# A change to a kernel

A Trainium2 kernel in raw Bass. Each change is traced through the code before it is run; then its result is given, and at the end why.

## The inputs

From the reference program:

~~~python
D_MODEL = 1024
BATCH = 1
SEQ = 1024
DEPTH = 2
N_MIXERS = 2
GRID_W = 64
N_MEM = 256
MEM_HEADS = 4
MEM_DH = 64
MEM_W = MEM_HEADS * MEM_DH
NA_HEADS = 12
NA_DH = 64
NA_W = NA_HEADS * NA_DH
WIN_H_MAX = 8
WIN_W = 16
ML_HEADS = 4
ML_DH = 192
ML_W = ML_HEADS * ML_DH
CONV_K = 5
CHUNK = 128
MIX_W = NA_W + MEM_W
N_EXPERTS = 16
N_GROUPS = 4
EXPERTS_PER_GROUP = N_EXPERTS // N_GROUPS
TOP_K = 2
D_EXPERT = 512
MOE_BLOCK = 128
ALPHA = (2 * DEPTH) ** 0.25
BETA = (8 * DEPTH) ** -0.25
LN_EPS = 1e-5
PLE_DIM = 256
MIX_WIDTH = D_MODEL
N_EVEN = (DEPTH + 1) // 2
N_ODD = DEPTH // 2
DEEPNORM_ALPHA = (2.0 * DEPTH) ** 0.25
DEEPNORM_BETA = (8.0 * DEPTH) ** -0.25
RMS_EPS = 1e-6
DN_HEADS = 4
DN_DK = 128
DN_DV = 128
DN_WIDTH = DN_HEADS * DN_DV
DN_QKV = 2 * DN_HEADS * DN_DK + DN_WIDTH
DN_AB = 4 * DN_HEADS
DN_CONV = 5
DN_CHUNK = 64
RK_HEADS = 8
RK_HEAD = 64
RK_WIDTH = RK_HEADS * RK_HEAD
RK_DECAY_LORA = 64
RK_ICLR_LORA = 64
RK_GN_EPS = 64e-5
HY_WIDTH = MIX_WIDTH
HY_EMB = 33
def setup_inputs(seed=0):
    out = dict(first_inputs(seed))
    for name, value in second_inputs(seed + 1).items():
        if name != "x":
            out[name + "_2"] = value
    return out
def setup_inputs(seed=0):
    import zlib
    import numpy as np
    out = dict(_drawn_inputs(seed))
    spreads = {}
    factors = {'mem_ln_g': 4.582,
     'mem_ln_b': 4.002,
     'na_rpb': 4.897,
     'ml_conv_b': 2.885,
     'ml_norm_g': 2.966,
     'ml_skip': 5.053,
     'dn_a_log_2': 2.898,
     'dn_norm_2': 64.0,
     'rk_w2_2': 40.085,
     'rk_a0_2': 8.0,
     'rk_a2_2': 3.065,
     'rk_k_k_2': 64.0,
     'rk_k_a_2': 57.161,
     'rk_r_k_2': 3.724,
     'rk_ln_w_2': 64.0,
     'rk_ln_b_2': 64.0,
     'hy_conv_b_2': 8.0,
     'hy_ffn_w1_2': 4.371,
     'hy_ffn_b1_2': 8.0,
     'hy_ffn_w2_2': 4.643,
     'hy_ffn_b2_2': 8.0,
     'hy_ffn_w3_2': 4.418,
     'hy_ffn_b3_2': 8.0,
     'hy_ffn_freq_2': 8.0,
     'hy_ffn_out_2': 4.542,
     'hy_deltas_2': 8.0,
     'ple_norm_2': 4.457,
     'ln_g_2': 4.137,
     'ln_b_2': 4.024}
    for name, (base, spread) in spreads.items():
        noise = np.random.default_rng([zlib.crc32(name.encode()), seed]).standard_normal(out[name].shape)
        drawn = base * np.exp(spread * noise) if base else spread * noise
        out[name] = jnp.asarray(drawn.astype(out[name].dtype))
    for name, factor in factors.items():
        out[name] = (out[name] * factor).astype(out[name].dtype)
    return out
~~~

## The kernel

This version passes the check below. Parts that the changes do not touch are left out, as marked.

~~~python
from contextlib import ExitStack, contextmanager
import numpy as np
import concourse.bass as bass
from concourse import mybir
ALU = mybir.AluOpType
ACT = mybir.ActivationFunctionType
F32 = mybir.dt.float32
I32 = mybir.dt.int32
AX = mybir.AxisListType.X
P = 128
BANK = 512
POOL_SEMS = []
# ... lines 13 to 19 left out
    def sb(self, name, shape, dt=F32):
        return self.ctx.enter_context(self.nc.sbuf_tensor(f"{self.name}_{name}", shape, dt))
# ... lines 22 to 44 left out
def product(nc, name, rhs, w, out, tile=P, unroll=2):
    K, F = w.shape
    N = rhs.shape[2]
# ... lines 48 to 61 left out
        stored = [s.pool_sem(f"stored{b}") for b in bufs]
# ... lines 63 to 106 left out
        self.rhs, self.tiles = rhs, tiles
# ... lines 108 to 111 left out
        self.products, self.kept = s.sem("products"), s.sem("kept")
# ... lines 113 to 145 left out
def project_tm(nc, name, xT, w, out, cblock):
    D, F = w.shape
    T = xT.shape[2]
    KD, NT, NB = D // P, T // P, F // cblock
# ... lines 150 to 155 left out
        w_loaded, products, copied, stored, turns = (s.sem(n) for n in ("w_loaded", "products", "copied", "stored", "turns"))
# ... lines 157 to 187 left out
def memory_keys(nc, mem, g, b, w_kv, ident, mem_kT_out, mem_v_out):
    M, D = mem.shape
    W2 = w_kv.shape[1]
    MT, KD, W = M // P, D // P, W2 // 2
# ... lines 192 to 205 left out
        m_loaded, w_loaded, chain, variances, roots, normed, turned, mT_ready, keys, values, kept, stored = (
            s.sem(n) for n in ("m_loaded", "w_loaded", "chain", "variances", "roots", "normed", "turned", "mT_ready", "keys",
                               "values", "kept", "stored"))
# ... lines 209 to 262 left out
def memory_attention(nc, name, q_rows, mem_kT_in, mem_v_in, ident, out_rows):
    T = q_rows.shape[1]
    DH = 64
    M = mem_kT_in.shape[2]
    SCALE = float(DH) ** -0.5
    steps = [(i, j) for i in range(T // P) for j in range(2)]
    N = len(steps)
# ... lines 270 to 281 left out
        q_loaded, scores, maxima, exps, probs, turned, probs_T, outs, kept, chain, stored = (
            s.sem(n) for n in ("q_loaded", "scores", "maxima", "exps", "probs", "turned", "probs_T", "outs", "kept", "chain", "stored"))
# ... lines 284 to 359 left out
def neighbourhood_attention(nc, hT, v_tm, bias, mask, ident, out_rows):
    T = hT.shape[1]
    DH, GW, WH = 64, 64, 8
    R = T // GW
    W = v_tm.shape[1]
    PAIRS = W // P
# ... lines 366 to 374 left out
    with Stage(nc, "na") as s:
# ... lines 376 to 390 left out
        mask_loaded, biased, scores, maxima, exps, probs, turned, probs_T, outs, kept, chain, stored, passed = (
            s.sem(n) for n in ("mask_loaded", "biased", "scores", "maxima", "exps", "probs", "turned", "probs_T",
                               "outs", "kept", "chain", "stored", "passed"))
        CH = 1 + 3 * R
# ... lines 395 to 509 left out
def project_and_norm(nc, name, mixedT, w, x_tm, alpha, xT, ident, g, b):
    D, F = w.shape
# ... lines 512 to 524 left out
        gb_loaded, products, added, variances, roots, normed, turned, kept, chain = (
            s.sem(n) for n in ("gb_loaded", "products", "added", "variances", "roots", "normed", "turned", "kept", "chain"))
# ... lines 527 to 590 left out
def add_and_norm(nc, name, x_rows, x_tm, place, y_rows, alpha, xT, ident, g, b):
    NT, D = x_tm.shape[1], x_tm.shape[2]
# ... lines 593 to 604 left out
        gb_loaded, used, variances, roots, scales, centred, normed, turned, kept, chain = (
            s.sem(n) for n in ("gb_loaded", "used", "variances", "roots", "scales", "centred", "normed", "turned", "kept", "chain"))
# ... lines 607 to 681 left out
SLOTS = 64
# ... lines 683 to 685 left out
def route(nc, name, xT, x_tm, router_w, router_b, tri, x_rows, tables):
    expert, fresh, place, token, weight = tables
    NT, T = x_tm.shape[1], xT.shape[2]
    KD, E = xT.shape[1], router_w.shape[1]
    G, GS = 4, E // 4
    BIG = 1e30
    NB = expert.shape[1]
    NL = NB // 2
    with Stage(nc, name) as s:
        rw = s.sb("rw", [P, KD, E])
        rb = s.sb("rb", [P, E])
# ... lines 697 to 705 left out
        one = s.sb("one", [P, NT])
# ... lines 707 to 713 left out
        passed = s.sb("passed", [P, NB, E])
# ... lines 715 to 860 left out
def expert_blocks(nc, name, tables, w_gate, w_up, w_down, ident, x_rows, y_rows):
    expert, fresh, place, token, weight = tables
    E, KD, F = w_gate.shape[0], w_gate.shape[1] // P, w_gate.shape[2]
    KF, D = w_down.shape[1] // P, w_down.shape[2]
    NB = expert.shape[1]
# ... lines 866 to 869 left out
    with Stage(nc, name + "e") as s:
# ... lines 871 to 902 left out
        with s.block() as block:
# ... lines 904 to 941 left out
            def _(pe):
                half = [slice(l * SLOTS, (l + 1) * SLOTS) for l in lanes]
# ... lines 944 to 1186 left out
def mlstm_scan(nc, qT, kT, kx, vx, ab, ident, masks, h_out):
# ... lines 1188 to 1190 left out
    U = 2 * HEADS
# ... lines 1192 to 1196 left out
    units = [(d, h) for d in range(2) for h in range(HEADS)]
    with Stage(nc, "ms") as s:
# ... lines 1199 to 1204 left out
        at = s.sb("at", [P, 3, U])
        am = s.sb("am", [P, U, P])
        wt = s.sb("wt", [P, U, P])
        M = s.sb("M", [P, U])
# ... lines 1209 to 1222 left out
        with s.block() as block:
# ... lines 1224 to 1284 left out
            def _(dve):
# ... lines 1286 to 1291 left out
                CH = 25
                with dve.Fori(0, NC) as t:
# ... lines 1294 to 1305 left out
                    for d in range(2):
                        r = slice(d * HEADS, (d + 1) * HEADS)
                        link(dve.tensor_tensor(wt[:, r, :], mk[:, 2 + d:3 + d, :].to_broadcast([P, HEADS, P]), xp[:, r, :], ALU.subtract))
                        last = P - 1 if d == 0 else 0
# ... lines 1310 to 1350 left out
def head_norm_gate(nc, name, h_sum, heads, eps, g, gate_rows, out_rows, ident, ctile, rms, skip=None, xc_rows=None,
# ... lines 1352 to 1357 left out
    with Stage(nc, name) as s:
# ... lines 1359 to 1375 left out
        with s.block() as block:
# ... lines 1377 to 1412 left out
            def _(dve):
# ... lines 1414 to 1416 left out
                for n in range(NT):
                    dve.wait_ge(b_loaded, 16 * n + 16)
                    dve.tensor_tensor(a[:, n, :], a[:, n, :], b[:, n % 2, :], ALU.add).then_inc(summed, 1)
                    dve.wait_ge(summed, n + 1)
# ... lines 1421 to 1468 left out
CK = 64
EXP_HALF = float(np.exp(-0.5))
class UnitInverse:
    PE, ACTS, DVES = 8, 6, 7
    def __init__(self, s, name, G, blk, eye, banks):
        self.G, self.blk, self.eye = G, blk, eye
# ... lines 1475 to 1478 left out
        self.products, self.by_act, self.by_dve, self.passed = (s.sem(f"{name}{n}") for n in ("products", "by_act", "by_dve", "passed"))
    def wide(self, x):
        return x.rearrange("p (a s) -> p a s", a=1).to_broadcast([P, self.G, CK])
    def tensor(self, pe, t, level):
# ... lines 1483 to 1495 left out
        if acts:
            pe.wait_ge(self.by_act, t * self.ACTS + acts)
        pe.wait_ge(self.by_dve, t * self.DVES + dves)
        pe.sem_inc(self.passed, 1)
        if level == 1:
            prod(self.pa, self.DT, self.D)
            last = prod(self.pb, self.D, self.DT)
        elif level == 2:
            prod(self.pa, self.D2T, self.D2)
            prod(self.pb, self.D2, self.D2T)
            last = prod(self.pc, self.D2, self.R)
        elif level == 3:
            prod(self.pa, self.D4T, self.D4)
            last = prod(self.pc, self.D4, self.R)
        elif level == 4:
            last = prod(self.pc, self.D8, self.R)
        elif level == 5:
            turn(self.pa, self.R)
            prod(self.pb, self.R, self.N)
            last = prod(self.pc, self.N, self.R)
        elif level == 6:
            last = prod(self.pa, self.MT, self.M)
        elif level == 7:
            last = prod(self.pc, self.M2, self.Z)
        else:
            last = prod(self.pa, self.Q, self.Z)
        last.then_inc(self.products, 1)
    def scalar(self, act, t, level):
        pairs = {1: ((self.D2, self.pa),), 2: ((self.D4, self.pa), (self.D4T, self.pb)), 3: ((self.D8, self.pa),),
                 5: ((self.M, self.pb), (self.Q, self.pa)), 6: ((self.M2, self.pa),), 8: ((self.inv_T, self.pa),)}[level]
        act.wait_ge(self.products, t * self.PE + level)
        for out, x in pairs:
            c = act.activation(out[:], x, ACT.Copy)
        c.then_inc(self.by_act, 1)
    def vector_start(self, dve, link):
# ... lines 1531 to 1533 left out
        dve.tensor_tensor(self.R[:], self.wide(self.eye[:]), self.DT[:], ALU.subtract).then_inc(self.by_dve, 1)
    def vector(self, dve, t, level, link):
        dve.wait_ge(self.products, t * self.PE + level)
        if level == 1:
            dve.tensor_copy(self.D2T[:], self.pb).then_inc(self.by_dve, 1)
        elif level <= 4:
            dve.wait_ge(self.by_dve, t * self.DVES + level)
            dve.tensor_tensor(self.R[:], self.R[:], self.pc, ALU.add).then_inc(self.by_dve, 1)
        elif level == 5:
            link(dve.tensor_copy(self.MT[:], self.pc))
            dve.tensor_tensor(self.Z[:], self.wide(self.eye[:]), self.MT[:], ALU.subtract).then_inc(self.by_dve, 1)
# ... lines 1545 to 1547 left out
def delta_inputs(nc, xT, w_qkv, w_gate, gate_rows, conv_w, ab, dt_bias, a_log, consts, ident, kqT_out, kx_out, vx_out, gt, etot):
    T = xT.shape[2]
    NT = T // P
    columns = lambda w: list(w.rearrange("(k p) (i f) -> i p k f", p=P, f=P)[i] for i in range(w.shape[1] // P))
    tiles = columns(w_qkv) + columns(w_gate)
    N, NI = len(tiles), w_qkv.shape[1] // P
# ... lines 1554 to 1558 left out
    with Stage(nc, "di") as s:
# ... lines 1560 to 1577 left out
        stored = [s.sem(f"stored{b}") for b in range(3)]
# ... lines 1579 to 1585 left out
        with s.block() as block:
# ... lines 1587 to 1648 left out
            def _(act):
# ... lines 1650 to 1660 left out
                for i in range(N + 2):
# ... lines 1662 to 1674 left out
                    if j in turning:
# ... lines 1676 to 1679 left out
                        act.activation(to[:, n % 2], tp[:], ACT.Copy).then_inc(turned_used, 1)
# ... lines 1681 to 1688 left out
            def _(dve):
# ... lines 1690 to 1709 left out
                dve.tensor_tensor(gt[:, :, 3, :], gv[1], gt[:, :, 0, :], ALU.subtract).then_inc(g4, 1)
# ... lines 1711 to 1735 left out
def rwkv_inputs(nc, xT, w_in, w_gate, gate_rows, mu, w0, a0, k_k, k_a, r_k, w2, a2, consts, resets, f_out, vT_out, bonus_out, pcs):
    W = vT_out.shape[0]
    T = xT.shape[2]
    PAIRS = W // P
    LR = w2.shape[1]
# ... lines 1741 to 1746 left out
    N = GATE + PAIRS
    tiles = [w_v[:, :, 3 * W:3 * W + 2 * LR], w_v[:, :, 3 * W + 2 * LR:3 * W + 3 * LR]]
    tiles += [w_v[:, :, i * W + p * P:i * W + (p + 1) * P] for p in range(PAIRS) for i in range(3)]
    tiles += [gate_v[:, :, p * P:(p + 1) * P] for p in range(PAIRS)]
    with Stage(nc, "ri") as s:
# ... lines 1752 to 1773 left out
        rows = Products(s, xT, tiles)
# ... lines 1775 to 1779 left out
        stored, v_stored, bonus_stored = (s.pool_sem(n) for n in ("stored", "v_stored", "bonus_stored"))
        with s.block() as block:
            @block.sync
            def _(sp):
                rows.load(sp, 0)
                sp.dma_start(m[:, 0:2, :], mu).then_inc(par_loaded, 16)
                for i, ap in enumerate((w0[0], w0[1], a0, k_k, k_a, r_k)):
                    sp.dma_start(par[:, i, :], ap).then_inc(par_loaded, 16)
                rows.load(sp, 1)
                for out_, ap in ((w2s[0:LR, 0, :], w2[0]), (w2s[LR:2 * LR, 0, :], w2[1]), (w2s[0:LR, 1, :], a2)):
# ... lines 1790 to 1846 left out
            def _(act):
                act.wait_ge(padded, 2)
                for n in range(N):
# ... lines 1850 to 1855 left out
                    rows.keep(act, n, x[0:tiles[n].shape[2], n % 3, 1:T + 1])
# ... lines 1857 to 1884 left out
            def _(dve):
# ... lines 1886 to 1893 left out
                def shift(n, out_, tile):
                    r = slice(0, tiles[n].shape[2])
# ... lines 1896 to 1907 left out
                for p in range(PAIRS):
# ... lines 1909 to 1918 left out
                    link(dve.tensor_scalar(k2[:], aap, 1.0, col(4), ALU.subtract, ALU.mult))
# ... lines 1920 to 1922 left out
                    dve.tensor_tensor(sgp[:, 0, :], cum[:, 0, :], sgp[:, 0, :], ALU.subtract).then_inc(cums, 1)
# ... lines 1924 to 1929 left out
                    link(dve.tensor_tensor(after, wide, after, ALU.subtract))
# ... lines 1931 to 1947 left out
def two_scans(nc, qkT, kx, vx, gt, etot, dn_masks, o_out, f, vT, pcs, rk_masks, y_out, eye, blk):
# ... lines 1949 to 1951 left out
    W = vT.shape[0]
    PAIRS = W // P
    U = 2 * PAIRS
    qk_v = qkT.rearrange("(k h p) (n t) -> n p k h t", p=P, h=HEADS, t=CK)
    v_v = vT.rearrange("(i p) (n t) -> n p i t", p=P, t=CK)
    A, B, K, R = range(4)
    with Stage(nc, "sc") as s:
# ... lines 1959 to 1965 left out
        at = s.sb("at", [P, 4, HEADS])
# ... lines 1967 to 1970 left out
        bank = [s.ps(f"p{i}", [P, HEADS * DK]) for i in range(4)]
        narrow = [b[:, 0:HEADS * CK].rearrange("p (h t) -> p h t", h=HEADS) for b in bank[0:3]]
        rows = [b[:].rearrange("p (h c) -> p h c", h=HEADS) for b in bank]
        inv = UnitInverse(s, "inv", HEADS, blk, eye, narrow)
        grp = narrow[0]
        kkp = bank[1][:].rearrange("p (a h t) -> p a h t", a=2, h=HEADS)
        q_out, o_out_ps, wp, s_out = rows[1], rows[2], rows[3], [rows[1], rows[0]]
        rx = [s.sb(f"rx{c}", [P, 2, 4, PAIRS, CK]) for c in range(2)]
# ... lines 1979 to 1986 stand in the diff
        r_loaded = [s.sem(f"r_loaded{c}") for c in range(2)]
        names = ("ready", "mask_loaded", "chain", "cur", "g_rows", "decays", "exps", "kks", "turned", "ks", "L_ready", "e2_ready",
# ... lines 1989 to 1997 stand in the diff
            @block.sync
            def _(sp):
                sp.dma_start(mk[:], dn_masks).then_inc(mask_loaded, 16)
                sp.dma_start(rmk[:], rk_masks).then_inc(mask_loaded, 16)
                def load(c, chunk):
                    for d in range(2):
# ... lines 2004 to 2008 left out
                        sp.dma_start(rv[c][:, d], v_v[n]).then_inc(r_loaded[c], 16)
                        sp.dma_start(kts[c][half[d]], kx.rearrange("(n t) (h c) -> n t h c", t=CK, c=DK)[n]).then_inc(loaded[c], 16)
                        sp.dma_start(vs[c][half[d]], vx.rearrange("(n t) (h c) -> n t h c", t=CK, c=DK)[n]).then_inc(loaded[c], 16)
                def store(chunk):
                    for d in range(2):
                        sp.dma_start(o_out[d].rearrange("(n t) (h c) -> n t h c", t=CK, c=DK)[chunk[d]], o[half[d]]).then_inc(stored, 16)
                def store_y(chunk):
                    for d in range(2):
                        for h in range(2):
                            sp.dma_start(y_out[d].rearrange("(n t) (q h e) -> n t h q e", t=CK, h=2, e=CK)[chunk[d], :, h],
                                         ry[half[h], d * PAIRS:(d + 1) * PAIRS, :]).then_inc(r_stored, 16)
                def turn(t, c, chunk, coming):
                    if coming:
                        sp.wait_ge(r_ys, t)
                        sp.sem_inc(turns, 1)
                        sp.wait_ge(s_ready, t * 2)
                        sp.wait_ge(states, t)
                        sp.sem_inc(turns, 1)
                        load(1 - c, coming)
                    sp.wait_ge(r_y_ready, t + 1)
                    sp.sem_inc(turns, 1)
                    store_y(chunk)
                    sp.wait_ge(o_ready, t + 1)
                    sp.sem_inc(turns, 1)
# ... lines 2033 to 2038 left out
                for c in range(2):
                    t = NC - 2 + c
                    turn(t, c, [t, NC - 1 - t], [t + 1, NC - 2 - t] if c == 0 else None)
                sp.wait_ge(stored, 32 * NC)
# ... lines 2043 to 2105 stand in the diff
                    pe.sem_inc(inv.passed, 1)
                    for h in range(HEADS):
                        for r in half:
                            mm = pe.matmul(grp[r, h, :], at[r, 0, h:h + 1].to_broadcast([CK, CK]), eye[r, :], start=True, stop=True)
                    mm.then_inc(g_rows, 1)
                def keys(t, c, pair):
                    x = xs[c]
                    pe.wait_ge(loaded[c], pair * 128 + 128)
                    for h in range(HEADS):
                        for d, r in enumerate(half):
# ... lines 2116 to 2118 left out
                def keys_of_state(t, c):
                    for h in range(HEADS):
                        for d, r in enumerate(half):
                            mm = pe.matmul(wp[r, h, :], xs[c][:, d, 1, h, :], state[:, d, h, :], start=True, stop=True)
                    mm.then_inc(ks, 1)
                def turn_L(t):
                    pe.wait_ge(L_ready, t + 1)
                    pe.wait_ge(o_ready, t)
                    pe.sem_inc(inv.passed, 1)
                    for h in range(HEADS):
                        for r in half:
                            mm = pe.matmul(inv.pc[r, h, :], inv.L[r, h, :], eye[r, :], start=True, stop=True)
                    mm.then_inc(turned, 1)
                def queries(t, c):
                    pe.wait_ge(inv.by_act, t * inv.ACTS + 4)
                    for h in range(HEADS):
                        for d, r in enumerate(half):
                            mm = pe.matmul(q_out[r, h, :], xs[c][:, d, 0, h, :], state[:, d, h, :], start=True, stop=True)
                    mm.then_inc(outs1, 1)
                def new(t):
                    pe.wait_ge(z_ready, t + 1)
                    pe.wait_ge(inv.by_act, t * inv.ACTS + inv.ACTS)
                    pe.sem_inc(inv.passed, 1)
                    for h in range(HEADS):
                        for r in half:
                            mm = pe.matmul(wp[r, h, :], inv.inv_T[r, h, :], z[r, h, :], start=True, stop=True)
                    mm.then_inc(news, 1)
                def end(t, c):
                    pe.wait_ge(new_ready, t + 1)
                    pe.wait_ge(o1_used, t + 1)
                    pe.sem_inc(inv.passed, 1)
                    for d in range(2):
                        for h in range(HEADS):
                            mm = pe.matmul(s_out[d][:, h, :], kts[c][half[d], h, :], vn[half[d], h, :], start=True, stop=True)
                    mm.then_inc(states, 1)
                    for h in range(HEADS):
                        for r in half:
                            mm = pe.matmul(o_out_ps[r, h, :], e2[r, h, :], vn[r, h, :], start=True, stop=True)
                    mm.then_inc(outs2, 1)
                pe.wait_ge(ready, 1)
                with pe.Fori(0, NC // 2) as pair:
                    for c in range(2):
# ... lines 2161 to 2164 left out
                        keys_of_state(t, c)
                        r_more(t, c)
                        turn_L(t)
                        r_level_1(t)
                        inv.tensor(pe, t, 1)
# ... lines 2170 to 2178 stand in the diff
                        r_u(t)
                        new(t)
                        r_end(t)
                        end(t, c)
            @block.scalar
            def _(act):
                with act.Fori(0, NC // 2) as pair:
                    for c in range(2):
                        t = pair * 2 + c
# ... lines 2188 to 2206 stand in the diff
                    return at[:, k, :].rearrange("p (h a) -> p h a", a=1).to_broadcast([P, HEADS, n])
                def now(t, link):
                    for d, r in enumerate(half):
                        n = t if d == 0 else (NC - 1) - t
                        dve.tensor_copy(at[r], gt[r, n]).then_inc(cur, 1)
# ... lines 2212 to 2216 left out
                def decay(t, link):
                    dve.wait_ge(g_rows, t + 1)
                    link(dve.tensor_tensor(e1[:], inv.wide(mk[:, 0, :]), grp, ALU.subtract))
                    link(dve.tensor_tensor(e2[:], inv.wide(mk[:, 1, :]), grp, ALU.add))
                    dve.tensor_tensor(e1[:], e1[:], cols(0), ALU.add).then_inc(decays, 1)
                    dve.tensor_tensor(e2[:], e2[:], cols(0), ALU.subtract).then_inc(decays, 1)
# ... lines 2223 to 2238 stand in the diff
                    link(dve.tensor_tensor(inv.L[:], e1[:], kkp[:, 0], ALU.mult))
                    dve.tensor_tensor(inv.L[:], inv.L[:], cols(2), ALU.mult).then_inc(L_ready, 1)
                    dve.tensor_tensor(e2[:], e2[:], kkp[:, 1], ALU.mult).then_inc(e2_ready, 1)
                def start(t, link):
                    dve.wait_ge(turned, t + 1)
                    dve.wait_ge(L_ready, t + 1)
                    link(dve.tensor_copy(inv.LT[:], inv.pc))
                    inv.vector_start(dve, link)
                def rest(t, c, link):
                    dve.wait_ge(ks, t + 1)
                    link(dve.tensor_tensor(z[:], wp, cols(1, DK), ALU.mult))
                    link(dve.tensor_tensor(z[:], vs[c][:], z[:], ALU.subtract))
                    dve.tensor_tensor(z[:], z[:], cols(2, DK), ALU.mult).then_inc(z_ready, 1)
                def out_of_state(t, link):
                    dve.wait_ge(outs1, t + 1)
                    dve.wait_ge(stored, t * 32)
                    dve.tensor_tensor(o[:], q_out, cols(1, DK), ALU.mult).then_inc(o1_used, 1)
                    for d in range(2):
                        link(dve.tensor_tensor(state[:, d], state[:, d], et[:, d].rearrange("p (h a) -> p h a", a=1).to_broadcast([P, HEADS, DK]),
# ... lines 2258 to 2273 stand in the diff
                first = Chain(dve, chain)
                first(dve.memset(state[:], 0.0))
                first(dve.memset(rstate[:], 0.0))
                first(dve.memset(o[:], 0.0))
# ... lines 2278 to 2284 stand in the diff
                        link = Chain(dve, chain, t * CH + 3)
                        now(t, link)
                        r_lower(t)
                        decay(t, link)
# ... lines 2289 to 2292 left out
                        for level in (1, 2, 3, 4, 5, 7):
                            rinv.vector(dve, t, level, link)
                            inv.vector(dve, t, level, link)
                            if level == 1:
# ... lines 2297 to 2307 stand in the diff
def hyena_inputs(nc, xT, w, gate_rows, conv_w, conv_b, ident, out):
    T = xT.shape[2]
    NG = gate_rows.shape[0] // P
    N = w.shape[1] // P
# ... lines 2312 to 2315 left out
    with Stage(nc, "hi") as s:
# ... lines 2317 to 2324 left out
        stored = [s.pool_sem(f"stored{b}") for b in range(2)]
        g_stored = [s.sem(f"g_stored{b}") for b in range(2)]
        cw_loaded, padded, chain, conv, turned, kept = (s.sem(n) for n in ("cw_loaded", "padded", "chain", "conv", "turned", "t_kept"))
        with s.block() as block:
# ... lines 2329 to 2354 left out
            def _(act):
                act.wait_ge(padded, 4)
                for i in range(N):
# ... lines 2358 to 2365 left out
                    if 0 <= j < NI:
# ... lines 2367 to 2369 left out
                        act.activation(to[j % 2][:], tp[j % 2][:], ACT.Copy).then_inc(kept, 1)
# ... lines 2371 to 2396 left out
def hyena_spectra(nc, featsT, times, not_first, w1, w2, w3, vecs, w_out, deltas, skip, dft_rows, dft_groups, dft_edge,
                  rows, spectra, edges):
    T = featsT.shape[1]
    E, FW = w1.shape
    N2 = T // P
    CB = BANK
    ORDER, D = 2, w_out.shape[1] // 4
    GROUPS = dft_groups.shape[1]
    PAIRS = GROUPS // 2
# ... lines 2406 to 2415 left out
    with Stage(nc, "hf") as s:
# ... lines 2417 to 2441 left out
        (loaded, consts_loaded, zeroed, consts, chain, layers, sines, reduced, absd, wins, raw, made, absv, summed, row_sums, evicted, norms, normed, units,
         spectra_made) = (s.sem(n) for n in (
             "loaded", "consts_loaded", "zeroed", "consts", "chain", "layers", "sines", "reduced", "absd", "wins", "raw", "made", "absv", "summed", "row_sums",
             "evicted", "norms", "normed", "units", "spectra_made"))
# ... lines 2446 to 2448 left out
        stored = [s.sem(f"stored{c}") for c in range(2)]
# ... lines 2450 to 2453 left out
        with s.block() as block:
            @block.sync
            def _(sp):
                sp.wait_ge(zeroed, 1)
                for b, r in enumerate((slice(0, FW), slice(FW, P))):
# ... lines 2459 to 2478 left out
                def load_pair(q, pr):
                    i = q * PAIRS + pr
                    if i >= 4:
                        before = i - 4
                        sp.wait_ge(units, before // PAIRS * UNITS + before % PAIRS + 2)
# ... lines 2484 to 2506 left out
            def _(pe):
# ... lines 2508 to 2536 left out
                def norm(q):
                    pe.wait_ge(summed, (q + 1) * (N2 - 1))
# ... lines 2539 to 2542 left out
                def second_step(q, u):
# ... lines 2544 to 2552 left out
                    mm.then_inc(units, 1)
# ... lines 2554 to 2568 left out
            def _(act):
                def sine_layers():
                    for i in range(6):
                        half = slice(i % 2 * BANK, (i % 2 + 1) * BANK)
                        act.wait_ge(reduced, i + 1)
                        act.activation(hd[:, half], rd[:, half], ACT.Sin).then_inc(sines, 1)
# ... lines 2575 to 2580 left out
                def magnitudes(q, n):
# ... lines 2582 to 2586 left out
                    else:
                        act.wait_ge(summed, q * (N2 - 1) + max(n - 2, 0))
                        act.activation(aw[:, n % 2], fb[:, i % 2], ACT.Abs).then_inc(absv, 1)
                def keep(q, n):
                    for r in range(2):
# ... lines 2592 to 2594 left out
                        act.activation(ro[:, k % 4, :], rp[:, r, :], ACT.Copy).then_inc(evicted, 1)
# ... lines 2596 to 2613 left out
            def _(pool):
                for q in range(len(JOBS)):
                    for n in range(1, N2):
                        k = q * (N2 - 1) + n
                        pool.wait_ge(absv, q * N2 + n + 1)
                        pool.wait_ge(summed, k - 1)
                        pool.tensor_tensor(ab[:, q % 2], ab[:, q % 2], aw[:, n % 2], ALU.add).then_inc(summed, 1)
            @block.vector
            def _(dve):
# ... lines 2623 to 2626 left out
                for i in range(6):
                    half = slice(i % 2 * BANK, (i % 2 + 1) * BANK)
# ... lines 2629 to 2650 left out
                def make_spectra(q, u):
# ... lines 2652 to 2655 left out
                    dve.wait_ge(units, w + 1)
# ... lines 2657 to 2676 left out
def hyena_convolve(nc, xv, dft_rows, dft_groups, idft_groups, idft_rows, spectra, edges, rows, back, z):
# ... lines 2678 to 2681 left out
    PAIRS = GROUPS // 2
# ... lines 2683 to 2689 left out
    with Stage(nc, "hc") as s:
# ... lines 2691 to 2707 left out
        (consts, row_sums, rows_kept, units, products, y_re, y_im, turned, turned_kept, results, done) = (s.sem(n) for n in (
# ... lines 2709 to 2720 left out
        for k, use in enumerate(uses):
# ... lines 2722 to 2731 left out
        with s.block() as block:
# ... lines 2733 to 2779 left out
            def _(pe):
# ... lines 2781 to 2792 left out
                def middle(q):
                    for pr in range(PAIRS + 2):
                        if pr < PAIRS:
# ... lines 2796 to 2803 left out
                            mm.then_inc(units, 1)
# ... lines 2805 to 2814 left out
                def last(q):
# ... lines 2816 to 2831 left out
            def _(act):
                def first(q):
                    for n in range(N2):
                        for r in range(2):
# ... lines 2836 to 2838 left out
                            act.activation(ro[:, k % 4, :], rp[:, ring[("first", q, n, r)] % 2, :], ACT.Copy).then_inc(rows_kept, 1)
                            act.wait_ge(rows_kept, k + 1)
                            act.dma_start(rows_out[q % HALVES, n, r], ro[:, k % 4, :]).then_inc(rows_stored[k % 4], 16)
                def middle(q):
                    for pr in range(PAIRS):
                        i = q * PAIRS + pr
                        act.wait_ge(turned, i + 1)
                        for gi in range(2):
                            k = 2 * i + gi
                            act.wait_ge(back_stored[k % 4], 16 * (k // 4))
                            act.activation(co[:, k % 4, :], cp[:, gi, :], ACT.Copy).then_inc(turned_kept, 1)
# ... lines 2850 to 2857 left out
            def _(pool):
                for i in range(len(JOBS) * PAIRS):
# ... lines 2860 to 2862 left out
                    pool.tensor_tensor(y[:, c, 0, :], t1[:, c, 0, :], t1[:, c, 1, :], ALU.subtract).then_inc(y_re, 1)
            @block.vector
            def _(dve):
                def middle(q):
                    for pr in range(PAIRS):
                        i = q * PAIRS + pr
                        c, b = i % 2, i % 4
                        dve.wait_ge(units, i + 1)
# ... lines 2871 to 2881 left out
                def last(q):
# ... lines 2883 to 2886 left out
                        dve.tensor_tensor(z[:, n, h * CB:(h + 1) * CB], rp[:, ring[("last", q, n, 0)] % 2, :], xx[:, h, n, :],
                                          ALU.mult).then_inc(done, 1)
# ... lines 2889 to 2893 left out
def gate_and_turn(nc, name, z, gate_rows, out_rows, ident):
    NT, D = z.shape[1], z.shape[2]
# ... lines 2896 to 2901 left out
        stored = [s.pool_sem(f"stored{c}") for c in range(2)]
        gated, turned, done = (s.sem(n) for n in ("gated", "turned", "done"))
# ... lines 2904 to 2941 left out
def layer_embedding(nc, name, xT, x_tm, pT, ple_w, ple_norm, ple_gate, ident):
    K2, T = pT.shape
    D = ple_gate.shape[0]
# ... lines 2945 to 2957 left out
        loaded, g_loaded, chain, es, kept, squares, roots, gates, sigs, added, consts = (s.sem(n) for n in (
            "loaded", "g_loaded", "chain", "es", "kept", "squares", "roots", "gates", "sigs", "added", "consts"))
        turned, turned_kept = s.sem("turned"), s.sem("turned_kept")
# ... lines 2961 to 3040 left out
DN_W, DN_HEADS, RK_W, RK_PAIRS, RK_LORA = 512, 4, 512, 4, 64
ALPHA = 4.0 ** 0.25
def build_program(nc, I, out):
# ... lines 3044 to 3048 left out
    with ExitStack() as kept:
        def sb(name, *shape):
            return kept.enter_context(nc.sbuf_tensor(name, list(shape), F32))
# ... lines 3052 to 3058 left out
        NB = expert_blocks_at_most(SEQ, N_EXPERTS)
# ... lines 3060 to 3142 left out
def constants():
# ... lines 3144 to 3154 left out
    add = lambda seen: np.where(seen, 0, -1e30).astype(f32)
# ... lines 3156 to 3159 left out
    both = lambda a, b: np.concatenate([a, b]).astype(f32)
    c["dn_masks"] = np.stack([both(add(below), add(above)), both(add(upto), add(frm))], 1)
    sums = np.zeros((P, 4, P), f32)
# ... lines 3163 to 3166 left out
    units = lambda f, b: np.stack([both(f, f)] * RK_PAIRS + [both(b, b)] * RK_PAIRS, 1)
# ... lines 3168 to 3257 left out
def kernel(**inputs):
# ... lines 3259 to 3268 left out
    result = run_bass_kernel_spmd(nc, [arrays], core_ids=[0])
    return result.results[0]["out"].reshape(1, SEQ, D_MODEL)
~~~

## The check

Each version is built for the chip and then run in the instruction-level simulator with its race detector on. The run must end, and the outputs must be finite and agree with the reference within bounds. A version can fail by a data race, a semaphore race, a deadlock, NaN or inf, wrong values, a read of memory that it has not written, or a refusal by the build. The simulator fills memory that was never written with NaN and refuses most reads of bytes that still belong to an earlier tile.

## Change 1, to the kernel above

~~~diff
--- before.py
+++ after.py
@@ -1979,8 +1979,8 @@
         rv = [s.sb(f"rv{c}", [P, 2, PAIRS, CK]) for c in range(2)]
         rmk = s.sb("rmk", [P, 3, U, CK])
         pc = s.sb("pc", [P, 2, PAIRS])
-        rak, rrb, rrk, rbt, rkt, rvt, rz, ru, ry, rstate = (
-            s.sb(n, [P, U, CK]) for n in ("rak", "rrb", "rrk", "rbt", "rkt", "rvt", "rz", "ru", "ry", "rstate"))
+        rak, rrb, rrk, rbt, rkt, rvt, rz, rzv, ru, ry, rstate = (
+            s.sb(n, [P, U, CK]) for n in ("rak", "rrb", "rrk", "rbt", "rkt", "rvt", "rz", "rzv", "ru", "ry", "rstate"))
         rb = [s.ps(f"r{i}", [P, U, CK]) for i in range(4)]
         rinv = UnitInverse(s, "rinv", U, blk, eye, [rb[0][:], rb[1][:], rb[2][:]])
         loaded = [s.sem(f"loaded{c}") for c in range(2)]
@@ -1989,9 +1989,9 @@
                  "z_ready", "news", "new_ready", "outs1", "o1_used", "outs2", "o_ready", "stored", "states", "s_ready", "turns")
         (ready, mask_loaded, chain, cur, g_rows, decays, exps, kks, turned, ks, L_ready, e2_ready, z_ready, news, new_ready,
          outs1, o1_used, outs2, o_ready, stored, states, s_ready, turns) = (s.sem(n) for n in names)
-        (r_pairs, r_masked, r_turned, r_kept, r_zs, r_z_ready, r_us, r_u_ready, r_states, r_s_ready, r_ys, r_y_ready, r_stored) = (
+        (r_pairs, r_masked, r_turned, r_kept, r_zs, r_z_ready, r_us, r_u_ready, r_states, r_s_ready, r_ys, r_y_ready, r_stored, r_known) = (
             s.sem(f"r_{n}") for n in (
-                "pairs", "masked", "turned", "kept", "zs", "z_ready", "us", "u_ready", "states", "s_ready", "ys", "y_ready", "stored"))
+                "pairs", "masked", "turned", "kept", "zs", "z_ready", "us", "u_ready", "states", "s_ready", "ys", "y_ready", "stored", "known"))
         half = [slice(0, CK), slice(CK, P)]
         units = [(d, p) for d in range(2) for p in range(PAIRS)]
         with s.block() as block:
@@ -2043,63 +2043,66 @@
                 sp.wait_ge(r_stored, 64 * NC)
             @block.tensor
             def _(pe):
-                def tiles(out, a, b, first=True, last=True):
-                    for u in range(U):
-                        for r in half:
-                            mm = pe.matmul(out[r, u, :], a(u)[r], b(u)[r], start=first and (last or u == 0), stop=last, skip_group_check=True)
-                    return mm
                 def S(q):
                     return lambda u: q[:, u, :]
                 def X(c, k):
                     return lambda u: rx[c][:, units[u][0], k, units[u][1], :]
-                def turned_tiles(out, a):
+                def eyes(u):
+                    return eye[:]
+                def straight(out, a, b, u, **flags):
+                    for r in half:
+                        mm = pe.matmul(out[r, u, :], a(u)[r], b(u)[r], skip_group_check=True, **flags)
+                    return mm
+                def crossed(out, a, b, u, **flags):
+                    for r, other in zip(half, half[::-1]):
+                        mm = pe.matmul(out[other, u, :], a(u)[r], b(u)[r], skip_group_check=True, **flags)
+                    return mm
+                def both(out, a, b, out2, a2, b2):
                     for u in range(U):
-                        for r in half:
-                            mm = pe.matmul(out[r, u, :], a(u)[r], eye[r, :], start=True, stop=True)
+                        straight(out, a, b, u, start=True, stop=True)
+                        mm = crossed(out2, a2, b2, u, start=True, stop=True)
                     return mm
                 def r_products(t, c, pair):
                     pe.wait_ge(r_loaded[c], pair * 64 + 64)
                     pe.wait_ge(r_u_ready, t)
                     pe.sem_inc(rinv.passed, 1)
-                    tiles(rb[0], X(c, A), X(c, B))
-                    tiles(rb[1], X(c, B), X(c, A)).then_inc(r_pairs, 1)
                     pe.wait_ge(r_s_ready, t)
                     pe.sem_inc(rinv.passed, 1)
-                    tiles(rb[2], X(c, K), X(c, A))
+                    both(rb[0], X(c, A), X(c, B), rb[2], X(c, K), X(c, A)).then_inc(r_pairs, 1)
                     pe.wait_ge(r_y_ready, t)
                     pe.sem_inc(rinv.passed, 1)
-                    tiles(rb[3], X(c, B), X(c, R)).then_inc(r_pairs, 1)
+                    both(rb[1], X(c, B), X(c, A), rb[3], X(c, K), X(c, R)).then_inc(r_pairs, 1)
                 def r_more(t, c):
                     pe.wait_ge(r_masked, t * 5 + 2)
                     pe.sem_inc(rinv.passed, 1)
-                    tiles(rb[0], X(c, K), X(c, R)).then_inc(r_pairs, 1)
-                    turned_tiles(rb[1], X(c, B)).then_inc(r_turned, 1)
+                    both(rb[0], X(c, B), X(c, R), rb[2], X(c, K), eyes).then_inc(r_pairs, 1)
                     pe.wait_ge(r_masked, t * 5 + 4)
                     pe.sem_inc(rinv.passed, 1)
-                    turned_tiles(rb[2], X(c, K)).then_inc(r_turned, 1)
-                    turned_tiles(rb[3], lambda u: rv[c][:, units[u][0], units[u][1], :]).then_inc(r_turned, 1)
+                    both(rb[1], X(c, B), eyes, rb[3], lambda u: rv[c][:, units[u][0], units[u][1], :], eyes).then_inc(r_turned, 1)
                 def r_level_1(t):
                     pe.wait_ge(r_masked, t * 5 + 5)
                     pe.wait_ge(r_kept, t * 3 + 3)
                     rinv.tensor(pe, t, 1)
                 def r_z(t, c):
-                    tiles(rb[3], X(c, A), S(rstate), last=False)
-                    tiles(rb[3], S(rak), S(rvt), first=False).then_inc(r_zs, 1)
+                    pe.wait_ge(rinv.by_act, t * rinv.ACTS + 4)
+                    pe.sem_inc(rinv.passed, 1)
+                    both(rb[3], X(c, A), S(rstate), rb[1], S(rak), S(rvt)).then_inc(r_zs, 1)
                 def r_y_of_state(t, c):
                     pe.wait_ge(r_z_ready, t + 1)
                     pe.sem_inc(rinv.passed, 1)
-                    tiles(rb[3], X(c, R), S(rstate), last=False)
+                    for u in range(U):
+                        straight(rb[3], X(c, R), S(rstate), u, start=(u == 0), stop=False)
                 def r_u(t):
                     pe.wait_ge(rinv.by_act, t * rinv.ACTS + rinv.ACTS)
                     pe.sem_inc(rinv.passed, 1)
-                    tiles(rb[1], S(rinv.inv_T), S(rz)).then_inc(r_us, 1)
+                    both(rb[1], S(rinv.inv_T), S(rz), rb[0], S(rkt), S(rvt)).then_inc(r_us, 1)
                 def r_end(t):
                     pe.wait_ge(r_u_ready, t + 1)
                     pe.sem_inc(rinv.passed, 1)
-                    tiles(rb[2], S(rbt), S(ru), last=False)
-                    tiles(rb[2], S(rkt), S(rvt), first=False).then_inc(r_states, 1)
-                    tiles(rb[3], S(rrb), S(ru), first=False, last=False)
-                    tiles(rb[3], S(rrk), S(rvt), first=False).then_inc(r_ys, 1)
+                    both(rb[2], S(rbt), S(ru), rb[1], S(rrk), S(rvt)).then_inc(r_states, 1)
+                    for u in range(U):
+                        mm = straight(rb[3], S(rrb), S(ru), u, start=False, stop=True)
+                    mm.then_inc(r_ys, 1)
                 def g_of_rows(t):
                     pe.wait_ge(cur, t * 4 + 4)
                     pe.wait_ge(s_ready, t * 2)
@@ -2170,9 +2173,8 @@
                         for level in range(2, 9):
                             rinv.tensor(pe, t, level)
                             inv.tensor(pe, t, level)
-                            if level == 4:
+                            if level == 6:
                                 r_z(t, c)
-                            if level == 6:
                                 queries(t, c)
                             if level == 7:
                                 r_y_of_state(t, c)
@@ -2188,19 +2190,24 @@
                         act.wait_ge(decays, t * 2 + 2)
                         act.activation(e1[:], e1[:], ACT.Exp).then_inc(exps, 1)
                         act.activation(e2[:], e2[:], ACT.Exp).then_inc(exps, 1)
-                        for i, kept in enumerate((rbt, rkt, rvt)):
-                            act.wait_ge(r_turned, t * 3 + i + 1)
-                            act.activation(kept[:], rb[1 + i][:], ACT.Copy).then_inc(r_kept, 1)
+                        act.wait_ge(r_pairs, t * 3 + 3)
+                        act.activation(rkt[:], rb[2][:], ACT.Copy).then_inc(r_kept, 1)
+                        act.wait_ge(r_turned, t + 1)
+                        act.activation(rbt[:], rb[1][:], ACT.Copy).then_inc(r_kept, 1)
+                        act.activation(rvt[:], rb[3][:], ACT.Copy).then_inc(r_kept, 1)
                         for level in (1, 2, 3, 5, 6, 8):
                             rinv.scalar(act, t, level)
                             inv.scalar(act, t, level)
+                            if level == 6:
+                                act.wait_ge(r_zs, t + 1)
+                                act.activation(rzv[:], rb[1][:], ACT.Copy).then_inc(r_known, 1)
                         act.wait_ge(r_us, t + 1)
                         act.activation(ru[:], rb[1][:], ACT.Copy).then_inc(r_u_ready, 1)
                         act.wait_ge(news, t + 1)
                         act.activation(vn[:], wp, ACT.Copy).then_inc(new_ready, 1)
-                        act.wait_ge(r_ys, t + 1)
+                        act.wait_ge(r_states, t + 1)
                         act.wait_ge(r_stored, t * 64)
-                        act.activation(ry[:], rb[3][:], ACT.Copy).then_inc(r_y_ready, 1)
+                        act.activation(ry[:], rb[1][:], ACT.Copy).then_inc(r_known, 1)
             @block.vector
             def _(dve):
                 def cols(k, n=CK):
@@ -2223,16 +2230,16 @@
                 def r_lower(t):
                     dve.wait_ge(r_pairs, t * 3 + 1)
                     dve.tensor_tensor(rinv.L[:], rmk[:, 0], rb[0][:], ALU.mult).then_inc(r_masked, 1)
-                    dve.tensor_tensor(rinv.LT[:], rmk[:, 1], rb[1][:], ALU.mult).then_inc(r_masked, 1)
+                    dve.tensor_tensor(rak[:], rmk[:, 1], rb[2][:], ALU.mult).then_inc(r_masked, 1)
                 def r_mask(t):
                     dve.wait_ge(r_pairs, t * 3 + 2)
-                    dve.tensor_tensor(rak[:], rmk[:, 1], rb[2][:], ALU.mult).then_inc(r_masked, 1)
-                    dve.tensor_tensor(rrb[:], rmk[:, 2], rb[3][:], ALU.mult).then_inc(r_masked, 1)
+                    dve.tensor_tensor(rinv.LT[:], rmk[:, 1], rb[1][:], ALU.mult).then_inc(r_masked, 1)
+                    dve.tensor_tensor(rrk[:], rmk[:, 2], rb[3][:], ALU.mult).then_inc(r_masked, 1)
                 def r_start(t, link):
-                    dve.wait_ge(r_masked, t * 5 + 2)
+                    dve.wait_ge(r_masked, t * 5 + 4)
                     rinv.vector_start(dve, link)
                     dve.wait_ge(r_pairs, t * 3 + 3)
-                    dve.tensor_tensor(rrk[:], rmk[:, 2], rb[0][:], ALU.mult).then_inc(r_masked, 1)
+                    dve.tensor_tensor(rrb[:], rmk[:, 2], rb[0][:], ALU.mult).then_inc(r_masked, 1)
                 def lower(t, link):
                     dve.wait_ge(exps, t * 2 + 2)
                     dve.wait_ge(kks, t + 1)
@@ -2258,16 +2265,25 @@
                                                ALU.mult))
                 def r_minus(t):
                     dve.wait_ge(r_zs, t + 1)
-                    dve.tensor_scalar(rz[:], rb[3][:], -1.0, None, ALU.mult).then_inc(r_z_ready, 1)
+                    dve.wait_ge(r_known, t * 2 + 1)
+                    dve.scalar_tensor_tensor(out=rz[:], in0=rb[3][:], scalar=-1.0, in1=rzv[:], op0=ALU.mult,
+                                             op1=ALU.subtract).then_inc(r_z_ready, 1)
                 def r_state(t, link):
+                    dve.wait_ge(r_us, t + 1)
+                    link(dve.tensor_tensor(rstate[:], rstate[:], rb[0][:], ALU.add))
                     dve.wait_ge(r_states, t + 1)
                     link(dve.tensor_tensor(rstate[:], rstate[:], rb[2][:], ALU.add))
                     dve.tensor_tensor(rstate[:], rstate[:], pc[:].rearrange("p d (q a) -> p (d q) a", a=1).to_broadcast([P, U, CK]),
                                       ALU.mult).then_inc(r_s_ready, 1)
-                def end(t):
+                def r_result(t):
+                    dve.wait_ge(r_ys, t + 1)
+                    dve.wait_ge(r_known, t * 2 + 2)
+                    dve.tensor_tensor(ry[:], ry[:], rb[3][:], ALU.add).then_inc(r_y_ready, 1)
+                def new_state(t):
                     dve.wait_ge(states, t + 1)
                     for d in range(2):
                         dve.tensor_tensor(state[:, d], state[:, d], s_out[d], ALU.add).then_inc(s_ready, 1)
+                def result(t):
                     dve.wait_ge(outs2, t + 1)
                     dve.wait_ge(o1_used, t + 1)
                     dve.tensor_tensor(o[:], o[:], o_out_ps, ALU.add).then_inc(o_ready, 1)
@@ -2278,7 +2294,7 @@
                 dve.wait_ge(mask_loaded, 32)
                 dve.memset(z[:], 0.0).then_inc(ready, 1)
                 dve.wait_ge(ready, 1)
-                CH = 20
+                CH = 21
                 with dve.Fori(0, NC // 2) as pair:
                     for c in range(2):
                         t = pair * 2 + c
@@ -2297,11 +2313,13 @@
                                 rest(t, c, link)
                             if level == 2:
                                 link(dve.tensor_tensor(kts[c][:], kts[c][:], cols(3, DK), ALU.mult))
-                            if level == 4:
+                            if level == 5:
                                 r_minus(t)
                         out_of_state(t, link)
                         r_state(t, link)
-                        end(t)
+                        new_state(t)
+                        r_result(t)
+                        result(t)
                         dve.wait_ge(s_ready, t * 2 + 2)
                         dve.wait_ge(r_s_ready, t + 1)
                         assert link.n == CH, link.n
~~~

### Trace

1. The diff, hunk by hunk.
- New SBUF tile `rzv` [P, U, CK]; new semaphore `r_known`.
- PE: `tiles` and `turned_tiles` become `straight`, `crossed` and `both`; `crossed` writes `out[other]` from operands on `r`. Banks `rb[0..3]` are reassigned; `r_turned` gets one increment per t.
- PE loop: `r_z` moves from level 4 to level 6.
- ACT: the copies `rkt`, `rbt`, `rvt` get new waits; `rzv` is copied from `rb[1]`; `ry` is copied from `rb[1]` on `r_states`.
- DVE: masks reassigned; `r_minus` becomes `scalar_tensor_tensor` at level 5; `r_state` gains a link; `end` is split; `r_result` is new; `CH` 21.

2. Shapes. With `RK_W` 512, PAIRS is 4 and U is 8. A bank `rb[i]` holds 8 × 64 fp32 = 2 KiB per partition. `rzv` adds 2 KiB; the total cannot be formed. The one new `link` in `r_state` accounts for CH 20 → 21.

3. Does the crossing keep values? Write h for a head in its own half.
- Crossed: `rak` (K,A), `rrk` (K,R), `rkt`, `rvt`. All four hold head h in the other half.
- `crossed(rak, rvt)`, `crossed(rkt, rvt)` and `crossed(rrk, rvt)` read both operands on half r, which holds the other head, and write to `other`, that head's own half.
- `rmk` is built by `both(f, f)` and `both(b, b)`, equal on both halves, so masks survive the swap.
- `rz` = −rb[3] − `rzv` = −(A·state + rak·rvt), as before. `rstate` gets rb[0] (rkt·rvt) and rb[2] (rbt·ru). `ry` = rrk·rvt + (R·state + rrb·ru).
The arithmetic matches the old sums.

4. Accumulation in `rb[3]`. `r_y_of_state` sets `start` at u = 0 for each half; later u find clear bits and overwrite, and `r_end` adds with `start=False`. The Trainium skill, page "PSUM — Partial Sum Buffer", gives this idiom for disjoint columns. Between the two, `r_u` writes rb[1], rb[0] and `r_end` writes rb[2], rb[1]; no `start` touches rb[3].

5. Do two row tiles meet in one bank × quadrant? In `both` for one u: row half 0 → out[0:64], row half 1 → out[64:128], row half 0 → out2[64:128], row half 1 → out2[0:64]. Within one call each region sees one row tile. Across calls, rb[2] at level 7 (straight) precedes `r_end` (straight); rb[1] in `r_u` is straight and in `r_end` crossed, with `r_u_ready >= t+1` between. rb[0] in `r_u` (crossed) follows level 8 behind `rinv.by_act >= 6t+6`. rb[2] crossed in `r_products` follows `r_s_ready >= t`; level-5 `pb` precedes `r_z` behind `by_act >= 6t+4`.

6. `r_products`, which reuses banks across t.
- First `both` writes rb[0], rb[2]. Both were last read in `r_state` of t−1, closed by `r_s_ready >= t`.
- Second writes rb[1], rb[3]. ACT read rb[1] into `ry` (`r_known` 2t), DVE waited for it and read rb[3] before `r_y_ready` t. The wait on `r_y_ready >= t` covers both.

7. `r_more`. `r_masked` counts at t = 0: L 1, rak 2, LT 3, rrk 4, rrb 5. The wait for 5t+2 frees rb[0] and rb[2]; 5t+4 frees rb[1] and rb[3]. `r_pairs` 3t+3 gates ACT on rb[2] and DVE on rb[0], different banks. `r_turned >= t+1` gates rb[1] and rb[3]. `r_level_1` waits for `r_masked` 5t+5 and `r_kept` 3t+3 before reusing the banks. `r_start` waits for 5t+4, which now includes LT. The order of `r_mask` and `r_start` is left out (lines 2289–2292), but counts 3, 4, 5 predate the change.

8. Can `r_z` deadlock? PE issues it after level 6 of both inverses. Level 6 waits on `by_dve`; the `dves` table is left out, but DVE makes count 6 in `rinv.vector` and `inv.vector` at level 5, both before `r_minus`. ACT runs scalar level 6 for both, then waits `r_zs`, then raises `r_known` to 2t+1. DVE passes `r_minus` and enters level 7. PE level 7 needs count 6 at most, since count 7 comes from its own product; level 8 needs count 7, which follows `r_minus`. `r_y_of_state` stands after level 7 and waits `r_z_ready`. No cycle forms.

9. Banks around `r_z`. rb[1] was read by ACT at level 5 as `M`; ACT counts are levels 1, 2, 3, 5 → 4, matching `6t+4`. Among the levels, DVE read it at level 1 only. ACT then reads rb[1] and DVE reads rb[3]. Levels 7 and 8 write rb[2] and rb[0]. `r_u` overwrites rb[1] after `by_act` 6t+6 and after `r_z_ready`, which follows `r_known` 2t+1; `rz` is ready by the same wait.

10. rb[0] in `r_u`. ACT read it as `inv_T` (count 6), and PE waits for that. ACT then reads rb[1] on `r_us` while DVE reads rb[0] on `r_us`. `r_end` writes rb[2], rb[1], rb[3], none of them rb[0]. Its rb[2] write follows DVE's level-7 read through level 8's wait.

11. The new update of `rstate` on `r_us >= t+1`. PE reads `rstate` in `r_z` and `r_y_of_state`, both issued before `r_u`. The Trainium skill, page "TensorE: Matmul & The Clock Gate", states that matmuls complete in program order, so `r_us` covers these reads. Next reads at t+1 follow `r_s_ready`.

12. `ry`. ACT writes it after `r_states` and `r_stored >= 64t`; SP's store of t−1 followed `r_y_ready` t, which orders DVE's earlier write. DVE adds after `r_known` 2t+2 and `r_ys`. ACT reads rb[1] while PE adds into rb[3], a different bank. On the last t the store follows `r_y_ready` NC.

13. `rzv` and `rz` across t. ACT writes `rzv` before DVE's first read. The write at t+1 follows `r_zs` t+2, which follows PE's wait on `r_z_ready` t+1. DVE's write of `rz` follows `r_zs`, after `r_u` of t−1.

14. Semaphore `r_known`. Could increment 2t+2 overtake the wait for 2t+1? It follows `r_states`, hence PE's wait on `r_z_ready`, hence DVE's wait. Increment 2t+3 follows `r_zs` t+2, after `r_y_ready` t+1, after DVE's wait for 2t+2. `r_zs` now has two waiters; ACT's wait precedes `r_known` 2t+1, upstream of the next increment. ACT's wait on `r_pairs` 3t+3 precedes `r_kept`; its wait on `r_states` precedes `r_y_ready`; DVE's wait on `r_us` precedes `r_s_ready`. The two adjacent waits in `r_products` each carry a `sem_inc`.

15. Removed wait: ACT no longer waits on `r_ys`. SP's `r_ys >= t` still guards `rx` and `rv`, since `r_ys` sits on the last RWKV matmul. Legality: `scalar_tensor_tensor` takes one PSUM input, one SBUF input and an immediate; crossed outputs start at partition 0 or 64, which the TensorE page of the Trainium skill lists among valid tile positions.

16. Weighing. No fault was found in values, banks or counts. The riskiest new access is the crossed write to rb[1] in `r_z`, closed by `pe.wait_ge(rinv.by_act, t * rinv.ACTS + 4)` and, for the following overwrite, by `r_z_ready`. Residual doubt lies in the omitted `acts` and `dves` table and in SBUF space. The forecast is a pass.

Verdict before the run: it passes the check (chance of passing: 80 in 100).

### Result

The version passed the check. It also gave the right result on a Trainium2 chip.

## Why change 1 passed

A near version failed with a data race:

~~~text
PsumBankConflict: PSUM bank conflict (core 0): PE WRITE(sc_r3) and the earlier PE WRITE(sc_r3) both use PSUM bank 7, partitions 64-95, and nothing orders them: the earlier instruction is PE instruction #7985 and engine PE is only synchronized with PE instructions through #7959. PSUM collision: two Tensor Engine matmuls from different row tiles (stationary operands at SBUF partitions 64 and 0, tiling mode 64x64) write the same PSUM bank quadrant (partitions 64-127 and 64-127) without ordering. The PE array runs different row tiles of one tiling mode concurrently; on trn2 this is NRT error 1004 (PSUM_COLLISION) at 4 or more fp32 columns per matmul and silently wrong sums at 1-2 columns.
[cut]
~~~

From that version to this one (the hunks that bear on the fault; 7 others are left out):

~~~diff
--- before.py
+++ after.py
@@ -2063,9 +2063,4 @@
                         mm = crossed(out2, a2, b2, u, start=True, stop=True)
                     return mm
-                def summed(out, a, b, a2, b2, started=False):
-                    for u in range(U):
-                        straight(out, a, b, u, start=(u == 0 and not started), stop=False)
-                        mm = crossed(out, a2, b2, (u + U // 2) % U, start=False, stop=(u >= U // 2))
-                    return mm
                 def r_products(t, c, pair):
                     pe.wait_ge(r_loaded[c], pair * 64 + 64)
@@ -2090,5 +2085,7 @@
                     rinv.tensor(pe, t, 1)
                 def r_z(t, c):
-                    summed(rb[3], X(c, A), S(rstate), S(rak), S(rvt)).then_inc(r_zs, 1)
+                    pe.wait_ge(rinv.by_act, t * rinv.ACTS + 4)
+                    pe.sem_inc(rinv.passed, 1)
+                    both(rb[3], X(c, A), S(rstate), rb[1], S(rak), S(rvt)).then_inc(r_zs, 1)
                 def r_y_of_state(t, c):
                     pe.wait_ge(r_z_ready, t + 1)
@@ -2099,12 +2096,12 @@
                     pe.wait_ge(rinv.by_act, t * rinv.ACTS + rinv.ACTS)
                     pe.sem_inc(rinv.passed, 1)
-                    for u in range(U):
-                        mm = straight(rb[1], S(rinv.inv_T), S(rz), u, start=True, stop=True)
-                    mm.then_inc(r_us, 1)
+                    both(rb[1], S(rinv.inv_T), S(rz), rb[0], S(rkt), S(rvt)).then_inc(r_us, 1)
                 def r_end(t):
                     pe.wait_ge(r_u_ready, t + 1)
                     pe.sem_inc(rinv.passed, 1)
-                    summed(rb[2], S(rbt), S(ru), S(rkt), S(rvt)).then_inc(r_states, 1)
-                    summed(rb[3], S(rrb), S(ru), S(rrk), S(rvt), started=True).then_inc(r_ys, 1)
+                    both(rb[2], S(rbt), S(ru), rb[1], S(rrk), S(rvt)).then_inc(r_states, 1)
+                    for u in range(U):
+                        mm = straight(rb[3], S(rrb), S(ru), u, start=False, stop=True)
+                    mm.then_inc(r_ys, 1)
                 def g_of_rows(t):
                     pe.wait_ge(cur, t * 4 + 4)
~~~

The weak point is `crossed`: its operands sit on half `r` and its output on `other`, so each partition half of a bank can be written from either row tile. The Trainium skill, page "PSUM — Partial Sum Buffer", states the rule: two TensorE writes from different row tiles of one tiling mode into one bank × quadrant collide unless software orders them. The message agrees.

In the near version, `summed(rb[3], ...)` issued `straight` and `crossed` into the same `out`. Partitions 64-127 received the straight write from stationary partition 64, then the crossed write from partition 0, with no wait between; the shift `(u + U // 2) % U` changes only columns. That is the pair in the message: `sc_r3`, partitions 64 and 0, likely in `r_z`, the first `summed` issued.

The passing version calls `both(rb[3], X(c, A), S(rstate), rb[1], S(rak), S(rvt))`, sending crossed products to a second bank; `r_u` and `r_end` do likewise with `rb[0]` and `rb[1]`. DVE forms the sums afterwards, through `rzv`, `rstate` and `ry`. Where a bank changes from straight to crossed between calls, a wait proves the earlier write complete: `pe.wait_ge(rinv.by_act, t * rinv.ACTS + 4)` in `r_z`, `pe.wait_ge(r_u_ready, t + 1)` in `r_end`. Before the change, `tiles` summed in one bank safely because each half kept its own row tile.

The trace in hindsight. Step 5 decided it: within one `both` each bank half sees one row tile, and waits separate the straight and crossed writes across calls, which is what the near version lacked.

Steps 8 and 10 rested on the left-out `dves` table: "level 8 needs count 7" was inferred from `DVES` being 7. Step 7 rested on the left-out order of `r_mask` and `r_start`. Step 3 read `both(f, f)` in `units` as the source of `rk_masks`, whose line is left out.

The pass settles the doubts on SBUF space for `rzv` and on a deadlock or race through those tables; the chip run gave the right result as well.

To carry over. When a change lets half-array matmuls write the PSUM partitions of the other half, list for each bank × quadrant the row tile of every consecutive write. Each change of row tile in one tiling mode within such a bank × quadrant needs a separate bank or quadrant, or a wait on the earlier matmul's completion or an explicit drain; different columns of the same bank do not separate them.
